# One transformer layer: feed-forward, linear attention and convolution, cross-attention, feed-forward

A Trainium2 kernel in Tile, and a series of changes to it. Each change is traced through the code, then its result is given.

The kernel keeps the activations transposed in eight `x` tiles and multiplies with operands split into a high and a low float32r part, three matmuls per product in `mm3`. Weights stream through `unit`: a DMA on the Sync queue into "raw", then a Scalar copy and a Vector subtract into "whi" and "wlo". Matmul results land in eight rotating PSUM banks, while most intermediate tiles share 44 slots under the tag "big". Small side jobs wait in the list `pend`, and `tick` issues one after each `mm3`; in the mixer, Python generators are stepped by hand with `next` to interleave gated linear attention, convolution and memory work. The order between engines comes from dependencies tracked per tile and per PSUM bank, and from slot releases.

## The inputs

The reference program's inputs, by name, type and shape:

~~~text
x: float32 [1, 512, 1024]
mem: float32 [1, 256, 1024]
ffn1_norm: float32 [1, 1024]
ffn1_w_gate: float32 [1, 1024, 2816]
ffn1_w_up: float32 [1, 1024, 2816]
ffn1_w_down: float32 [1, 2816, 1024]
mix_norm: float32 [1, 1024]
w_in: float32 [1, 1024, 3104]
gate_fwd_w: float32 [1, 16, 256]
gate_fwd_b: float32 [1, 256]
gate_bwd_w: float32 [1, 16, 256]
gate_bwd_b: float32 [1, 256]
gla_norm: float32 [1, 512]
conv_w: float32 [1, 3, 512]
conv_b: float32 [1, 512]
w_out: float32 [1, 1024, 1024]
xattn_norm: float32 [1, 1024]
mem_norm: float32 [1, 1024]
xattn_w_q: float32 [1, 1024, 1024]
xattn_w_kv: float32 [1, 1024, 2048]
xattn_w_o: float32 [1, 1024, 1024]
ffn2_norm: float32 [1, 1024]
ffn2_w_gate: float32 [1, 1024, 2816]
ffn2_w_up: float32 [1, 1024, 2816]
ffn2_w_down: float32 [1, 2816, 1024]
final_norm: float32 [1024]
~~~

## The kernel

This version passes the check below.

~~~python
from contextlib import ExitStack
import concourse.bass as bass
import concourse.tile as tile
from concourse import mybir
from concourse.masks import make_identity
from concourse._compat import with_exitstack
F32 = mybir.dt.float32
F32R = mybir.dt.float32r
I32 = mybir.dt.int32
AF = mybir.ActivationFunctionType
ALU = mybir.AluOpType
AX = mybir.AxisListType
P = 128
T = 512
D = 1024
KD = D // P
DFF = 2816
KF = DFF // P
NM = 256
EPS = 1e-6
H = 4
NCH = 8
WARM = 10
AHEAD = 150
@with_exitstack
def layer_kernel(ctx: ExitStack, tc: tile.TileContext, t: dict, outT: bass.AP):
    nc = tc.nc
    const = ctx.enter_context(tc.tile_pool(name="const", bufs=1))
    resid = ctx.enter_context(tc.tile_pool(name="resid", bufs=1))
    wpool = ctx.enter_context(tc.tile_pool(name="wpool", bufs=2))
    act = ctx.enter_context(tc.tile_pool(name="act", bufs=1))
    tmp = ctx.enter_context(tc.tile_pool(name="tmp", bufs=2))
    small = ctx.enter_context(tc.tile_pool(name="small", bufs=2))
    psum = ctx.enter_context(tc.tile_pool(name="psum", bufs=8, space=bass.MemoryType.PSUM))
    def after(later, earlier):
        tc.add_manual_dep(later.ins, earlier.ins.name,
                          mybir.DependencyInfo(mybir.DependencyClass.NoSync, mybir.DependencyReason.DATA),
                          reason="order of the activation tables")
    def bank(name):
        return psum.tile([P, T], F32, tag="bank", name=name)
    def big(name, dt=F32):
        return act.tile([P, T], dt, tag="big", name=name, bufs=44)
    def unit(src, n, name):
        raw = wpool.tile([P, n], F32, tag="raw", name=f"raw_{name}", bufs=4)
        hi = wpool.tile([P, n], F32R, tag="whi", name=f"whi_{name}", bufs=3)
        lo = wpool.tile([P, n], F32R, tag="wlo", name=f"wlo_{name}", bufs=3)
        if src is not None:
            with tc.high_priority(AHEAD):
                nc.sync.dma_start(raw, src)
                wsplit(raw, hi, lo, slice(0, n))
            return hi, lo
        return raw, hi, lo
    def wsplit(raw, hi, lo, c):
        nc.scalar.activation(hi[:, c], raw[:, c], AF.Copy)
        nc.vector.tensor_tensor(lo[:, c], raw[:, c], hi[:, c].bitcast(F32), ALU.subtract)
    def mm3(ps, whi, wlo, xhi, xlo, start, stop):
        nc.tensor.matmul(ps, lhsT=whi, rhs=xhi, start=start, stop=False)
        nc.tensor.matmul(ps, lhsT=whi, rhs=xlo, start=False, stop=False)
        nc.tensor.matmul(ps, lhsT=wlo, rhs=xhi, start=False, stop=stop)
        tick()
    pend = []
    def tick():
        if pend:
            pend.pop(0)()
    def flush():
        while pend:
            pend.pop(0)()
    def mm_cols(ps, w, x, ks, first=True, last=True, tok=slice(0, T)):
        whi, wlo = w
        for n, (kw, kx) in enumerate(ks):
            c = slice(kw * P, (kw + 1) * P)
            mm3(ps, whi[:, c], wlo[:, c], x[kx][0][:, tok], x[kx][1][:, tok],
                first and n == 0, last and n == len(ks) - 1)
    ALL = [(k, k) for k in range(KD)]
    ones = const.tile([P, P], F32, name="ones")
    nc.gpsimd.memset(ones, 1.0)
    mhalf8 = const.tile([P, 8], F32, name="mhalf")
    nc.gpsimd.memset(mhalf8, -0.5)
    mhalf = mhalf8[:, 0:4]
    first_table = small.tile([P, 4], F32, tag="warm", name="first_table", bufs=1)
    nc.scalar.activation(first_table, mhalf, AF.Silu)
    wps = bank("warm")
    for i in range(WARM):
        nc.tensor.matmul(wps[:, 0:P], lhsT=ones, rhs=ones, start=(i == 0), stop=(i == WARM - 1))
    onesr = const.tile([P, P], F32R, name="onesr")
    nc.scalar.activation(onesr, ones, AF.Copy)
    ident = const.tile([P, P], F32, name="ident")
    make_identity(nc, ident)
    gains = const.tile([P, 6, KD], F32, name="gains")
    headc = const.tile([P, 2 * H], F32, name="headc")
    convc = const.tile([P, 4, 4], F32, name="convc")
    G1, GMIX, GXA, GMEM, G2, GFIN = range(6)
    x = [resid.tile([P, T], F32, name=f"x{d}") for d in range(KD)]
    xs = [(resid.tile([P, T], F32R, name=f"xh{d}"), resid.tile([P, T], F32R, name=f"xl{d}"))
          for d in range(KD)]
    def split(src, hi, lo):
        nc.scalar.activation(hi, src, AF.Copy)
        nc.vector.tensor_tensor(lo, src, hi.bitcast(F32), ALU.subtract)
    def scaled_split(src, g, hi, lo):
        nc.scalar.activation(hi, src, AF.Copy, scale=g)
        nc.vector.scalar_tensor_tensor(lo, src, g, hi.bitcast(F32), ALU.mult, ALU.subtract)
    def rstd_tok(sq, n, width, name):
        ps = bank(f"rt_{name}")
        r = small.tile([P, n], F32, tag="rt", name=f"r_{name}", bufs=3)
        def one(i, m):
            nc.tensor.matmul(ps[:, i:i + 1], lhsT=sq[m][:, i * P:(i + 1) * P], rhs=ones[:, 0:1],
                             start=(i == 0 and m == 0), stop=(i == n - 1 and m == len(sq) - 1), skip_group_check=True)
        def rest():
            ms = small.tile([P, n], F32, tag="ms", name=f"ms_{name}")
            nc.vector.tensor_scalar(ms, ps[:, 0:n], 1.0 / width, EPS, ALU.mult, ALU.add)
            nc.gpsimd.tensor_tensor(r, ms, mhalf[:, 0:n], ALU.pow)
        todo = [[lambda i=i, m=m: one(i, m) for i in range(n)] for m in range(len(sq))]
        todo[-1].append(rest)
        return r, todo
    def spread(r, n, name, parts=2):
        flush()
        if parts == 1:
            ps = bank(f"sp_{name}")[:, 0:n * P]
            dg = tmp.tile([P, T], F32, tag="sq", name=f"dg_{name}", bufs=2)[:, 0:n * P]
            nc.vector.tensor_tensor(dg.rearrange("p (i c) -> p i c", c=P), ident.unsqueeze(1).broadcast_to([P, n, P]),
                                    r.unsqueeze(2).broadcast_to([P, n, P]), ALU.mult)
            nc.tensor.matmul(ps, lhsT=ones, rhs=dg, start=True, stop=True)
            return ps
        ps = bank(f"sp_{name}")[:, 0:n * P]
        rh = small.tile([P, n], F32R, tag="rh", name=f"rh_{name}")
        rl = small.tile([P, n], F32R, tag="rl", name=f"rl_{name}")
        nc.vector.tensor_copy(rh, r)
        nc.vector.tensor_tensor(rl, r, rh.bitcast(F32), ALU.subtract)
        for m, part in enumerate((rh, rl)):
            dg = tmp.tile([P, T], F32R, tag="sq", name=f"dg_{name}{m}", bufs=2)[:, 0:n * P]
            nc.vector.tensor_tensor(dg.rearrange("p (i c) -> p i c", c=P), ident.unsqueeze(1).broadcast_to([P, n, P]),
                                    part.bitcast(F32).unsqueeze(2).broadcast_to([P, n, P]), ALU.mult)
            nc.tensor.matmul(ps, lhsT=onesr, rhs=dg, start=(m == 0), stop=(m == 1))
        return ps
    class Norm:
        def __init__(self, gi, name):
            self.gi, self.name = gi, name
            self.ssq = tmp.tile([P, T], F32, tag="ssq", name=f"ssq_{name}", bufs=1)
        def scale(self, d):
            if self.gi != GFIN:
                scaled_split(x[d], gains[:, self.gi, d:d + 1], xs[d][0], xs[d][1])
        def square(self, d):
            if d == 0:
                nc.scalar.activation(self.ssq, x[d], AF.Square)
            else:
                sq = tmp.tile([P, T], F32, tag="sq", name=f"sq_{self.name}{d}", bufs=2)
                nc.scalar.activation(sq, x[d], AF.Square)
                nc.gpsimd.tensor_tensor(self.ssq, self.ssq, sq, ALU.add)
        def add(self, d):
            self.scale(d)
            self.square(d)
        def tok(self):
            self.r, todo = rstd_tok([self.ssq], 4, D, self.name)
            pend.extend(todo[0])
            return self.r
        def rows(self):
            ps = spread(self.r, 4, self.name)
            rstd = tmp.tile([P, T], F32, tag="rstd", name=f"rstd_{self.name}", bufs=1)
            nc.scalar.copy(rstd, ps)
            return rstd
    DOWN = ((0, 8), (8, 15), (15, KF))
    def first_units(wgu, norm):
        g, u = unit(None, D, "ga0"), unit(None, D, "ua0")
        for k in range(0, KD, 2):
            c = slice(k * P, (k + 2) * P)
            for d in (k, k + 1):
                nc.sync.dma_start(x[d], t["xT"][d * P:(d + 1) * P, :])
                if d == k:
                    nc.sync.dma_start(g[0][:, c], wgu[0, 0][:, c])
                else:
                    nc.sync.dma_start(u[0][:, c], wgu[0, 1][:, c])
        for k in range(0, KD, 2):
            c = slice(k * P, (k + 2) * P)
            norm.scale(k)
            wsplit(*g, c)
            wsplit(*u, c)
            norm.scale(k + 1)
        return g[1:], u[1:]
    def ffn(wgu, wd, norm, nxt, name, first=None):
        hs = []
        rstd = None
        def finish(f, pg, pu):
            a = tmp.tile([P, T], F32, tag="fa", name=f"fa_{name}{f}")
            nc.vector.tensor_tensor(a, pg, rstd, ALU.mult)
            s = tmp.tile([P, T], F32, tag="fs", name=f"fs_{name}{f}")
            nc.scalar.activation(s, a, AF.Silu)
            b = tmp.tile([P, T], F32, tag="fb", name=f"fb_{name}{f}")
            nc.vector.tensor_tensor(b, pu, rstd, ALU.mult)
            h = tmp.tile([P, T], F32, tag="fh", name=f"fh_{name}{f}")
            nc.gpsimd.tensor_tensor(h, s, b, ALU.mult)
            hh, hl = big(f"hh_{name}{f}", F32R), big(f"hl_{name}{f}", F32R)
            split(h, hh, hl)
            hs.append((hh, hl))
        waiting = []
        wait = 1 if first is None else 2
        for f in range(KF):
            pg, pu = bank(f"pg_{name}{f}"), bank(f"pu_{name}{f}")
            if f == 0 and first is not None:
                g, u = first
                for k in range(KD):
                    mm_cols(pg, g, xs, [(k, k)], k == 0, k == KD - 1)
                    mm_cols(pu, u, xs, [(k, k)], k == 0, k == KD - 1)
                for d in range(KD):
                    norm.square(d)
            else:
                if f == wait:
                    norm.tok()
                mm_cols(pg, unit(wgu[f, 0], D, f"g{name}{f}"), xs, ALL)
                flush()
                mm_cols(pu, unit(wgu[f, 1], D, f"u{name}{f}"), xs, ALL)
                if f == wait:
                    rstd = norm.rows()
            waiting.append((f, pg, pu))
            if rstd is not None:
                for w in waiting:
                    finish(*w)
                waiting = []
        for d in range(KD):
            us = [unit(wd[d, :, k0 * P:k1 * P], (k1 - k0) * P, f"d{name}{d}{k0}") for k0, k1 in DOWN]
            if nxt is None and d == KD - 1:
                finale(us, hs)
                return
            ps = bank(f"pd_{name}{d}")
            for u, (k0, k1) in zip(us, DOWN):
                mm_cols(ps, u, hs, [(k - k0, k) for k in range(k0, k1)], k0 == 0, k1 == KF)
            nc.vector.scalar_tensor_tensor(x[d], ps, 0.5, x[d], ALU.mult, ALU.add)
            (nxt or nf).add(d)
    def finale(us, hs):
        last = KD - 1
        half = T // 2
        toks = [slice(i * half, (i + 1) * half) for i in range(2)]
        sq = [tmp.tile([P, T], F32, tag="sq", name=f"sq_f{i}", bufs=2)[:, 0:half] for i in range(2)]
        parts = [rstd_tok([nf.ssq[:, tok], sq[i]], half // P, D, f"f{i}") for i, tok in enumerate(toks)]
        for i, tok in enumerate(toks):
            y = [tmp.tile([P, T], F32, tag=("fa", "fb", "fs", "fh")[d], name=f"y{d}_{i}") for d in range(KD // 2)]
            def gain(d, tok=tok, y=y):
                nc.scalar.activation(y[d // 2][:, (d % 2) * half:(d % 2 + 1) * half], x[d][:, tok], AF.Copy,
                                     scale=gains[:, GFIN, d:d + 1])
            def out(i=i, tok=tok, y=y):
                ps = spread(parts[i][0], half // P, f"f{i}", 1)
                for d in range(KD // 2):
                    nc.vector.tensor_tensor(y[d].rearrange("p (e c) -> p e c", c=half),
                                            y[d].rearrange("p (e c) -> p e c", c=half),
                                            ps.unsqueeze(1).broadcast_to([P, 2, half]), ALU.mult)
                    nc.sync.dma_start(outT[2 * d * P:2 * (d + 1) * P, tok].rearrange("(e p) c -> p e c", p=P),
                                      y[d].rearrange("p (e c) -> p e c", c=half))
            for d in range(last):
                gain(d)
            ps = bank(f"pd_f{i}")[:, 0:half]
            if i == 0:
                pend.extend([lambda: None] * 10 + parts[0][1][0] + parts[1][1][0])
            for u, (k0, k1) in zip(us, DOWN):
                mm_cols(ps, u, hs, [(k - k0, k) for k in range(k0, k1)], k0 == 0, k1 == KF, tok)
            nc.vector.scalar_tensor_tensor(x[last][:, tok], ps, 0.5, x[last][:, tok], ALU.mult, ALU.add)
            nc.vector.tensor_tensor(sq[i], x[last][:, tok], x[last][:, tok], ALU.mult)
            gain(last)
            if i == 0:
                pend.extend([lambda: None] * 3 + parts[0][1][1] + [lambda: None] * 7 + [out])
            else:
                flush()
                for f in parts[1][1][1]:
                    f()
                out()
    nc.scalar.dma_start(gains, t["gains"])
    n1 = Norm(G1, "n1")
    first = first_units(t["w1gu"], n1)
    nmix = Norm(GMIX, "nmix")
    ffn(t["w1gu"], t["w1d"], n1, nmix, "a", first)
    win = t["win"]
    NP = H // 2
    DIRS = range(2)
    nc.sync.dma_start(headc, t["headc"])
    nc.sync.dma_start(convc, t["convc"])
    gbias = const.tile([P, 2 * NP], F32, name="gbias")
    for r in DIRS:
        for hh in range(2):
            nc.sync.dma_start(gbias[hh * 64:(hh + 1) * 64, r * NP:(r + 1) * NP],
                              t["headc"][r * 64:(r + 1) * 64, hh:H:2])
    gatew = big("gatew")[0:32, :]
    for r in DIRS:
        nc.sync.dma_start(gatew[:, r * NP * P:(r + 1) * NP * P].rearrange("p (h c) -> p h c", c=64),
                          t["gatew"].rearrange("p (h r c) -> p r h c", r=2, c=64)[:, r])
    gh, gl = big("gh", F32R)[0:32, :], big("gl", F32R)[0:32, :]
    split(gatew, gh, gl)
    mraw = [big(f"mraw{i}") for i in range(KD // 2)]
    for i in range(KD // 2):
        nc.sync.dma_start(mraw[i], t["memT"][i])
    mf = const.tile([P, P], F32, name="mf")
    mb = const.tile([P, P], F32, name="mb")
    nc.gpsimd.memset(mf, 1.0)
    nc.gpsimd.memset(mb, 1.0)
    nc.gpsimd.affine_select(mf, mf, pattern=[[1, P]], compare_op=ALU.is_ge, fill=0.0, base=0, channel_multiplier=-1)
    nc.gpsimd.affine_select(mb, mb, pattern=[[-1, P]], compare_op=ALU.is_ge, fill=0.0, base=0, channel_multiplier=1)
    mdiag = const.tile([P, 2, 64], F32, name="mdiag")
    for r, mask in enumerate((mf, mb)):
        for p in range(2):
            blk = slice(p * 64, (p + 1) * 64)
            nc.vector.tensor_copy(mdiag[blk, r, :], mask[blk, blk])
    rst = [big(f"rst{r}") for r in DIRS]
    for r, first_of in enumerate((0, 63)):
        nc.gpsimd.memset(rst[r], 1.0)
        nc.gpsimd.memset(rst[r][:, first_of:T:64], 0.0)
    VK = {0: (256, 4), 1: (288, 3)}
    vps = {}
    def vz(part, at=None, then=None):
        width, per = VK[part]
        for i in range(4):
            if part == 0:
                if i % 2 == 0:
                    vb = bank(f"vps0{i}")
                vps[0, i] = vb[:, (i % 2) * width:(i % 2 + 1) * width]
            else:
                vps[1, i] = bank(f"vps1{i}")[:, 0:width]
        for j, src in enumerate(win[f"v{part}"]):
            n = min(per, KD - j * per)
            whi, wlo = unit(src[:, 0:n * width], n * width, f"wv{part}{j}")
            for kk in range(n):
                k = j * per + kk
                if k == at:
                    then()
                c = slice(kk * width, (kk + 1) * width)
                for i in range(4):
                    tk = slice(i * P, (i + 1) * P)
                    st = k == 0 and (part == 1 or i % 2 == 0)
                    for m, (xv, wv) in enumerate(((0, whi), (0, wlo), (1, whi))):
                        nc.tensor.matmul(vps[part, i], lhsT=xs[k][xv][:, tk], rhs=wv[:, c], start=st and m == 0,
                                         stop=(k == KD - 1 and m == 2), skip_group_check=True)
                    tick()
    vz(1, 4, nmix.tok)
    rtok = nmix.r
    v = [big(f"v{i}") for i in range(4)]
    zn = small.tile([P, 4, 32], F32, tag="zn", name="zn", bufs=1)
    flush()
    for i in range(4):
        nc.vector.tensor_scalar_mul(zn[:, i, :], vps[1, i][:, 256:288], rtok[:, i:i + 1])
    rstd = nmix.rows()
    for i in range(4):
        nc.vector.tensor_scalar_mul(v[i][:, 256:512], vps[1, i][:, 0:256], rtok[:, i:i + 1])
    q2 = [big(f"q2_{j}") for j in range(NP)]
    k2 = [big(f"k2_{j}") for j in range(NP)]
    def qk(dst, key, j, sc, between=None):
        ps = bank(f"{key}ps{j}")
        w = unit(win[key][j], D, f"w{key}{j}")
        mm_cols(ps, w, xs, ALL[:4], True, False)
        if between:
            between()
        mm_cols(ps, w, xs, ALL[4:], False, True)
        nc.vector.scalar_tensor_tensor(dst[j], ps, sc, rstd, ALU.mult, ALU.mult)
    zh = tmp.tile([32, T], F32R, tag="fa", name="zh")
    zl = tmp.tile([32, T], F32R, tag="fa", name="zl")
    def turn_z():
        zps = bank("zps")
        for i in range(4):
            nc.tensor.transpose(zps[0:32, i * P:(i + 1) * P], zn[:, i, :], ident)
        nc.scalar.copy(zh, zps[0:32, :])
        nc.vector.tensor_tensor(zl, zps[0:32, :], zh.bitcast(F32), ALU.subtract)
    GT = [(r, j) for j in range(NP) for r in DIRS]
    lgs, ts, lns = {}, {}, []
    def gates():
        for r, j in GT:
            ps = bank(f"gps{r}{j}")
            n = r * NP + j
            c = slice(n * P, (n + 1) * P)
            mm3(ps, gh[:, c], gl[:, c], zh, zl, True, True)
            ta = big(f"ta{r}{j}")
            nc.scalar.activation(ta, ps, AF.Abs, bias=gbias[:, n:n + 1])
            mn = big(f"mn{r}{j}")
            nc.vector.tensor_scalar(mn, ps, gbias[:, n:n + 1], 0.0, ALU.add, ALU.min)
            lgs[r, j] = mn
            ts[r, j] = ta
        exps = [nc.scalar.activation(ts[g], ts[g], AF.Exp, scale=-1.0) for g in GT]
        lns.extend(nc.scalar.activation(ts[g], ts[g], AF.Ln, bias=1.0) for g in GT)
        for ln in lns:
            for e in exps:
                after(ln, e)
        for g in GT:
            nc.vector.tensor_tensor(lgs[g], lgs[g], ts[g], ALU.subtract)
    qk(q2, "q", 0, 0.125, turn_z)
    qk(q2, "q", 1, 0.125, gates)
    qin, kin, kst, dec = {}, {}, {}, {}
    def gate(r, j):
        bc, lg = ts[r, j], lgs[r, j]
        if r == 0:
            nc.vector.tensor_tensor_scan(bc, rst[0], lg, 0.0, ALU.mult, ALU.add)
        else:
            nc.vector.tensor_tensor_scan(bc[:, ::-1], rst[1][:, ::-1], lg[:, ::-1], 0.0, ALU.mult, ALU.add)
        last_of = 63 if r == 0 else 0
        blh = small.tile([P, NCH], F32, tag="bl", name=f"bl{r}{j}", bufs=4)
        nc.vector.tensor_copy(blh, bc[:, last_of:T:64])
        nc.vector.tensor_tensor(lg.rearrange("p (n c) -> p n c", c=64), blh.unsqueeze(2).broadcast_to([P, NCH, 64]),
                                bc.rearrange("p (n c) -> p n c", c=64), ALU.subtract)
        dh = small.tile([P, NCH], F32, tag="dec", name=f"dec{r}{j}", bufs=4)
        e1 = big(f"e1{r}{j}")
        e = nc.scalar.activation(e1, bc, AF.Exp, scale=1.0 / 16.0)
        for ln in lns:
            after(e, ln)
        nc.scalar.activation(lg, lg, AF.Exp, scale=1.0 / 16.0)
        nc.scalar.activation(bc, bc, AF.Exp, scale=-1.0 / 16.0)
        nc.scalar.activation(dh, blh, AF.Exp, scale=1.0 / 16.0)
        dec[r, j] = dh
        nc.vector.tensor_tensor(lg, k2[j], lg, ALU.mult)
        kst[r, j] = lg
        nc.gpsimd.tensor_tensor(bc, k2[j], bc, ALU.mult)
        kin[r, j] = bc
        nc.gpsimd.tensor_tensor(e1, q2[j], e1, ALU.mult)
        qin[r, j] = e1
    qk(k2, "k", 0, 1.0)
    qk(k2, "k", 1, 1.0)
    gate(0, 0)
    vz(0)
    for i in range(4):
        nc.vector.tensor_scalar_mul(v[i][:, 0:256], vps[0, i], rtok[:, i:i + 1])
    gate(1, 0)
    ROWS = [slice(0, 64), slice(64, 128)]
    sr = []
    mixed = [None] * KD
    def gla(j):
        Ss = {}
        def S(r, rows, n):
            return Ss[r][n // 4][rows, (n % 4) * P:(n % 4 + 1) * P]
        for r in DIRS:
            tp = bank(f"tp{r}{j}")
            for i in range(4):
                nc.tensor.transpose(tp[:, i * P:(i + 1) * P], kst[r, j][:, i * P:(i + 1) * P], ident)
            kn = big(f"kn{r}{j}")
            nc.scalar.copy(kn, tp)
            Ss[r] = [big(f"S{r}{j}{i}") for i in range(2)]
            order = list(range(NCH)) if r == 0 else list(range(NCH))[::-1]
            nc.gpsimd.memset(S(r, slice(0, P), order[0]), 0.0)
            yield
            dS = [bank(f"dS{r}{j}{i}") for i in range(2)]
            for n in order:
                tk = ROWS[n % 2]
                for hh in range(2):
                    h = 2 * j + hh
                    nc.tensor.matmul(dS[n % 2][ROWS[hh], (n // 2) * P:(n // 2 + 1) * P],
                                     lhsT=kn[tk, (n // 2) * P + hh * 64:(n // 2) * P + (hh + 1) * 64],
                                     rhs=v[n // 2][tk, h * P:(h + 1) * P],
                                     start=n in order[:2], stop=n in order[-2:], skip_group_check=True)
            def ds(n):
                return dS[n % 2][:, (n // 2) * P:(n // 2 + 1) * P]
            full = slice(0, P)
            nc.vector.tensor_copy(S(r, full, order[1]), ds(order[0]))
            for a, b in zip(order[1:], order[2:]):
                nc.vector.scalar_tensor_tensor(S(r, full, b), S(r, full, a), dec[r, j][:, a:a + 1], ds(a),
                                               ALU.mult, ALU.add)
            yield
        aps = [bank(f"ap{j}{hh}") for hh in range(2)]
        both = []
        for hh in range(2):
            bt = big(f"both{j}{hh}")
            nc.gpsimd.memset(bt, 0.0)
            both.append(bt)
        HALF = T // 2
        for r in DIRS:
            for i in range(4):
                for p in range(2):
                    c = slice(i * P + p * 64, i * P + (p + 1) * 64)
                    for hh in range(2):
                        nc.tensor.matmul(aps[hh][ROWS[p], r * HALF + i * 64:r * HALF + (i + 1) * 64],
                                         lhsT=kin[r, j][ROWS[hh], c], rhs=qin[r, j][ROWS[hh], c],
                                         start=(r == 0 and i == 0), stop=(r == 1 and i == 3), skip_group_check=True)
        att = big(f"att{j}")
        for hh in range(2):
            nc.vector.copy_predicated(both[hh].rearrange("p (r i c) -> p r i c", r=2, c=64),
                                      mdiag.bitcast(I32).unsqueeze(2).broadcast_to([P, 2, 4, 64]),
                                      aps[hh].rearrange("p (r i c) -> p r i c", r=2, c=64))
            nc.vector.tensor_tensor(att[:, hh * HALF:(hh + 1) * HALF], both[hh][:, 0:HALF], both[hh][:, HALF:T],
                                    ALU.add)
        yield
        ops = [bank(f"ops{j}{p}") for p in range(2)]
        def oc(hh, i):
            return slice(hh * HALF + i * 64, hh * HALF + (i + 1) * 64)
        for i in range(4):
            for hh in range(2):
                h = 2 * j + hh
                for p in range(2):
                    nc.tensor.matmul(ops[p][:, oc(hh, i)], lhsT=v[i][ROWS[p], h * P:(h + 1) * P],
                                     rhs=att[ROWS[p], oc(hh, i)], start=(i == 0 and hh == 0), stop=False,
                                     skip_group_check=True)
        def states(same):
            for i in range(4):
                for r in DIRS:
                    for hh in range(2):
                        p = hh if same else 1 - hh
                        n = 2 * i + p
                        nc.tensor.matmul(ops[p][:, oc(hh, i)], lhsT=S(r, ROWS[hh], n),
                                         rhs=qin[r, j][ROWS[hh], n * 64:(n + 1) * 64], start=False,
                                         stop=(not same and i == 3 and r == 1), skip_group_check=True)
        states(True)
        seen = small.tile([P, 2], F32, tag="seen", name=f"seen{j}")
        for p in range(2):
            nc.vector.tensor_copy(seen[:, p:p + 1], ops[p][:, T - 1:T])
        yield
        states(False)
        os, sqs = [], []
        for hh in range(2):
            sq, o = big(f"osq{j}{hh}"), big(f"o{j}{hh}")
            for p in range(2):
                def tok_(t_):
                    return t_.rearrange("p (i q c) -> p i q c", q=2, c=64)[:, :, p, :]
                src = ops[p][:, hh * HALF:(hh + 1) * HALF].rearrange("p (i c) -> p i c", c=64)
                nc.scalar.activation(tok_(sq), src, AF.Square)
                nc.vector.tensor_tensor(tok_(o), src, tok_(sr[2 * j + hh]), ALU.mult)
            os.append(o)
            sqs.append(sq)
        yield
        rps = bank(f"rt_o{j}")
        r8 = small.tile([P, 8], F32, tag="rt", name=f"r_o{j}", bufs=3)
        def sums(hh, i):
            nc.tensor.matmul(rps[:, hh * 4 + i:hh * 4 + i + 1], lhsT=sqs[hh][:, i * P:(i + 1) * P],
                             rhs=ones[:, 0:1], start=(hh == 0 and i == 0), stop=(hh == 1 and i == 3),
                             skip_group_check=True)
        def roots():
            ms = small.tile([P, 8], F32, tag="ms", name=f"ms_o{j}")
            nc.vector.tensor_scalar(ms, rps[:, 0:8], 1.0 / P, EPS, ALU.mult, ALU.add)
            nc.gpsimd.tensor_tensor(r8, ms, mhalf8, ALU.pow)
        pend.extend([lambda hh=hh, i=i: sums(hh, i) for hh in range(2) for i in range(4)] + [roots])
        yield
        flush()
        rh = small.tile([P, 8], F32R, tag="rh", name=f"rh_o{j}")
        rl = small.tile([P, 8], F32R, tag="rl", name=f"rl_o{j}")
        nc.vector.tensor_copy(rh, r8)
        nc.vector.tensor_tensor(rl, r8, rh.bitcast(F32), ALU.subtract)
        dgs = []
        for hh in range(2):
            for m, part in enumerate((rh, rl)):
                dg = big(f"dg_o{j}{hh}{m}", F32R)
                nc.vector.tensor_tensor(dg.rearrange("p (i c) -> p i c", c=P),
                                        ident.unsqueeze(1).broadcast_to([P, 4, P]),
                                        part[:, hh * 4:hh * 4 + 4].bitcast(F32).unsqueeze(2).broadcast_to([P, 4, P]),
                                        ALU.mult)
                dgs.append(dg)
        yield
        for hh in range(2):
            h = 2 * j + hh
            ps = bank(f"sp_o{h}")
            for m in range(2):
                nc.tensor.matmul(ps, lhsT=onesr, rhs=dgs[2 * hh + m], start=(m == 0), stop=(m == 1))
            nc.vector.scalar_tensor_tensor(os[hh], os[hh], headc[:, H + h:H + h + 1], ps, ALU.mult, ALU.mult)
            ah, al = big(f"ah{h}", F32R), big(f"al{h}", F32R)
            split(os[hh], ah, al)
            mixed[h] = (ah, al)
        yield
    rstd2 = big("rstd2")
    nc.vector.tensor_tensor(rstd2, rstd, rstd, ALU.mult)
    def conv(j):
        cps = bank(f"cps{j}")
        mm_cols(cps, unit(win["c"][j], D, f"wc{j}"), xs, ALL)
        cs = tmp.tile([P, T], F32, tag="fa", name=f"cs{j}")
        nc.vector.tensor_tensor(cs, cps, rstd2, ALU.mult)
        yield
        xps = bank(f"xps{j}")
        mm_cols(xps, unit(win["x"][j], D, f"wx{j}"), xs, ALL)
        u = tmp.tile([P, T], F32, tag="fh", name=f"u{j}")
        nc.vector.tensor_tensor(u, xps, cs, ALU.mult)
        cv = tmp.tile([P, T], F32, tag="fb", name=f"cv{j}")
        nc.scalar.activation(cv, u, AF.Identity, scale=convc[:, j, 1:2], bias=convc[:, j, 3:4])
        nc.vector.scalar_tensor_tensor(cv[:, 1:T], u[:, 0:T - 1], convc[:, j, 0:1], cv[:, 1:T], ALU.mult, ALU.add)
        nc.vector.scalar_tensor_tensor(cv[:, 0:T - 1], u[:, 1:T], convc[:, j, 2:3], cv[:, 0:T - 1], ALU.mult, ALU.add)
        nc.gpsimd.tensor_tensor(cv, cv, rstd, ALU.mult)
        yield
        bps = bank(f"bps{j}")
        mm_cols(bps, unit(win["b"][j], D, f"wb{j}"), xs, ALL)
        bs = tmp.tile([P, T], F32, tag="fs", name=f"bs{j}")
        nc.vector.tensor_tensor(bs, bps, cv, ALU.mult)
        ch, cl = big(f"ch{j}", F32R), big(f"cl{j}", F32R)
        split(bs, ch, cl)
        mixed[4 + j] = (ch, cl)
        yield
    mem = {}
    def mem_squares():
        mssq = big("mssq")
        nc.scalar.activation(mssq, mraw[0], AF.Square)
        for i in range(1, KD // 2):
            sq = tmp.tile([P, T], F32, tag="sq", name=f"msq{i}", bufs=2)
            nc.scalar.activation(sq, mraw[i], AF.Square)
            nc.vector.tensor_tensor(mssq, mssq, sq, ALU.add)
        r_, todo = rstd_tok([mssq[:, 0:NM], mssq[:, NM:2 * NM]], 2, D, "mem")
        for part in todo:
            pend.extend(part)
        mem["r"] = r_
    def mem_rows():
        mem["rows"] = big("mr")[:, 0:NM]
        nc.scalar.copy(mem["rows"], spread(mem["r"], 2, "mem"))
    ms = []
    def mem_split(d):
        raw = mraw[d // 2][:, (d % 2) * NM:(d % 2 + 1) * NM]
        f = tmp.tile([P, T], F32, tag="fa", name=f"mf{d}")[:, 0:NM]
        nc.vector.scalar_tensor_tensor(f, raw, gains[:, GMEM, d:d + 1], mem["rows"], ALU.mult, ALU.mult)
        m2 = big(f"mem{d}", F32R)
        split(f, m2[:, 0:NM], m2[:, NM:2 * NM])
        ms.append(m2)
    def evict_split(ps, hi, lo):
        nc.scalar.activation(hi, ps, AF.Copy)
        nc.vector.tensor_tensor(lo, ps, hi.bitcast(F32), ALU.subtract)
    mk = []
    def mem_keys():
        for n in range(KD):
            ps = bank(f"mkps{n}")
            whi, wlo = unit(t["wk"][n], D, f"wk{n}")
            for k in range(KD):
                c = slice(k * P, (k + 1) * P)
                mm3(ps[:, 0:NM], whi[:, c], wlo[:, c], ms[k][:, 0:NM], ms[k][:, NM:2 * NM], k == 0, k == KD - 1)
            m2 = big(f"mk{n}", F32R)
            evict_split(ps[:, 0:NM], m2[:, 0:NM], m2[:, NM:2 * NM])
            mk.append(m2)
            yield
    mv = []
    def mem_values():
        mvp = [[bank(f"mvp{i}{c}") for c in range(2)] for i in range(2)]
        for k in range(KD):
            whi, wlo = unit(t["wv"][k], D, f"wmv{k}")
            for i in range(2):
                for c in range(2):
                    cs = slice(c * T, (c + 1) * T)
                    mh, ml = ms[k][:, i * P:(i + 1) * P], ms[k][:, NM + i * P:NM + (i + 1) * P]
                    nc.tensor.matmul(mvp[i][c], lhsT=mh, rhs=whi[:, cs], start=(k == 0), stop=False)
                    nc.tensor.matmul(mvp[i][c], lhsT=mh, rhs=wlo[:, cs], start=False, stop=False)
                    nc.tensor.matmul(mvp[i][c], lhsT=ml, rhs=whi[:, cs], start=False, stop=(k == KD - 1))
                    tick()
            if k < KD - 1:
                yield
        for i in range(2):
            row = []
            for c in range(2):
                vh, vl = big(f"mvh{i}{c}", F32R), big(f"mvl{i}{c}", F32R)
                evict_split(mvp[i][c], vh, vl)
                row.append((vh, vl))
            mv.append(row)
        yield
    def silu_r():
        for h in range(H):
            rps = bank(f"rps{h}")
            mm_cols(rps, unit(win["r"][h], D, f"wr{h}"), xs, ALL)
            a = tmp.tile([P, T], F32, tag="fa", name=f"ra{h}")
            nc.vector.tensor_tensor(a, rps, rstd, ALU.mult)
            s = big(f"rs{h}")
            nc.scalar.activation(s, a, AF.Silu)
            sr.append(s)
            yield
    def chain(gens):
        for g in gens:
            yield from g
    g0, g1 = gla(0), gla(1)
    cv = chain(conv(j) for j in range(4))
    rr, kk = silu_r(), mem_keys()
    next(cv)
    next(g0)
    next(cv)
    next(g0)
    gate(0, 1)
    next(g0)
    next(cv)
    next(g0)
    gate(1, 1)
    next(rr)
    next(g0)
    next(rr)
    mem_squares()
    next(cv)
    next(g0)
    next(cv)
    mem_rows()
    next(g0)
    next(g1)
    next(cv)
    next(g0)
    mem_split(0)
    mem_split(1)
    next(g1)
    next(rr)
    mem_split(2)
    mem_split(3)
    next(g0)
    next(g1)
    next(g1)
    next(rr)
    next(g0)
    mem_split(4)
    mem_split(5)
    next(g1)
    next(cv)
    next(g1)
    next(cv)
    next(g1)
    mem_split(6)
    mem_split(7)
    next(g1)
    for _ in range(3):
        next(kk)
    next(g1)
    next(kk)
    next(kk)
    next(g1)
    for _ in cv:
        pass
    for _ in kk:
        pass
    for _ in mem_values():
        pass
    def project(w, src, order, nxt, name):
        for d in range(KD):
            ps = bank(f"pp_{name}{d}")
            mm_cols(ps, unit(w[d], D, f"{name}{d}"), src, order)
            nc.vector.tensor_tensor(x[d], ps, x[d], ALU.add)
            nxt.add(d)
    nxa = Norm(GXA, "nxa")
    project(t["wout"], mixed, [(i, (i + 4) % KD) for i in range(KD)], nxa, "wo")
    sc = small.tile([P, 4], F32, tag="sc", name="sc", bufs=1)
    qx = []
    def queries(n):
        ps = bank(f"qxps{n}")
        mm_cols(ps, unit(t["wq"][n], D, f"wq{n}"), xs, ALL)
        qh, ql = big(f"qxh{n}", F32R), big(f"qxl{n}", F32R)
        nc.scalar.activation(qh, ps, AF.Copy)
        nc.vector.tensor_tensor(ql, ps, qh.bitcast(F32), ALU.subtract)
        qx.append((qh, ql))
    p_t = {}
    def scores(h):
        pe2 = [big(f"pe{h}{i}") for i in range(2)]
        p_t[h] = [pe2[i // 2][:, (i % 2) * NM:(i % 2 + 1) * NM] for i in range(4)]
        for i in range(4):
            sp = bank(f"sp{h}{i}")
            tk = slice(i * P, (i + 1) * P)
            for j in range(2):
                n = 2 * h + j
                kh, kl = mk[n][:, 0:NM], mk[n][:, NM:2 * NM]
                nc.tensor.matmul(sp[:, 0:NM], lhsT=qx[n][0][:, tk], rhs=kh, start=(j == 0), stop=False)
                nc.tensor.matmul(sp[:, 0:NM], lhsT=qx[n][0][:, tk], rhs=kl, start=False, stop=False)
                nc.tensor.matmul(sp[:, 0:NM], lhsT=qx[n][1][:, tk], rhs=kh, start=False, stop=(j == 1))
            pe = p_t[h][i]
            mx = small.tile([P, 1], F32, tag="mx", name=f"mx{h}{i}", bufs=4)
            nc.vector.reduce_max(mx, sp[:, 0:NM], AX.X)
            nb = small.tile([P, 1], F32, tag="nb", name=f"nb{h}{i}", bufs=4)
            nc.vector.scalar_tensor_tensor(nb, mx, -1.0, sc[:, i:i + 1], ALU.mult, ALU.mult)
            sm = small.tile([P, 1], F32, tag="sm", name=f"sm{h}{i}", bufs=4)
            nc.scalar.activation(pe, sp[:, 0:NM], AF.Exp, scale=sc[:, i:i + 1], bias=nb, accum_out=sm)
            ri = small.tile([P, 1], F32, tag="ri", name=f"ri{h}{i}", bufs=4)
            nc.vector.reciprocal(ri, sm)
            nc.vector.tensor_scalar_mul(pe, pe, ri)
    pts = {}
    def turn(h):
        pts[h] = []
        for m in range(2):
            tp = bank(f"xtp{h}{m}")
            for i in range(4):
                nc.tensor.transpose(tp[:, i * P:(i + 1) * P], p_t[h][i][:, m * P:(m + 1) * P], ident)
            ph, pl = big(f"pth{h}{m}", F32R), big(f"ptl{h}{m}", F32R)
            nc.scalar.activation(ph, tp, AF.Copy)
            nc.vector.tensor_tensor(pl, tp, ph.bitcast(F32), ALU.subtract)
            pts[h].append((ph, pl))
    xo = []
    def values(h):
        for j in range(2):
            n = 2 * h + j
            op = bank(f"xop{n}")
            for m in range(2):
                cs = slice((n % 4) * P, (n % 4 + 1) * P)
                vh, vl = mv[m][n // 4]
                mm3(op, vh[:, cs], vl[:, cs], pts[h][m][0], pts[h][m][1], m == 0, m == 1)
            oh, ol = big(f"xoh{n}", F32R), big(f"xol{n}", F32R)
            nc.scalar.activation(oh, op, AF.Copy)
            nc.vector.tensor_tensor(ol, op, oh.bitcast(F32), ALU.subtract)
            xo.append((oh, ol))
    queries(0)
    rx = nxa.tok()
    queries(1)
    nc.vector.tensor_scalar_mul(sc, rx, 1.0 / 16.0)
    for h in range(1, H):
        queries(2 * h)
        scores(h - 1)
        queries(2 * h + 1)
        turn(h - 1)
        if h > 1:
            values(h - 2)
    scores(H - 1)
    values(H - 2)
    n2 = Norm(G2, "n2")
    early = 2
    wo = []
    for d in range(early):
        wo.append((bank(f"pp_wx{d}"), unit(t["wxo"][d], D, f"wx{d}")))
        mm_cols(wo[d][0], wo[d][1], xo, ALL[:6], True, False)
    turn(H - 1)
    wo.append((bank(f"pp_wx{early}"), unit(t["wxo"][early], D, f"wx{early}")))
    mm_cols(wo[early][0], wo[early][1], xo, ALL[:6], True, False)
    values(H - 1)
    for d in range(KD):
        if d < len(wo):
            ps = wo[d][0]
            mm_cols(ps, wo[d][1], xo, ALL[6:], False, True)
        else:
            ps = bank(f"pp_wx{d}")
            mm_cols(ps, unit(t["wxo"][d], D, f"wx{d}"), xo, ALL)
        nc.vector.tensor_tensor(x[d], ps, x[d], ALU.add)
        n2.add(d)
    nf = Norm(GFIN, "nf")
    ffn(t["w2gu"], t["w2d"], n2, None, "b")
def _cols(w):
    k, n = w.shape
    return w.reshape(k // P, P, n // P, P).transpose(2, 1, 0, 3).reshape(n // P, P, k)
def _rows(w, g):
    k, n = w.shape
    return w.reshape(k // (P * g), g, P, n).transpose(0, 2, 1, 3).reshape(k // (P * g), P, g * n)
def _layout(i):
    import numpy as np
    a = {}
    a["xT"] = i["x"][0].T
    a["memT"] = i["mem"][0].T.reshape(KD // 2, 2, P, NM).transpose(0, 2, 1, 3).reshape(KD // 2, P, 2 * NM)
    g = [i["ffn1_norm"][0], i["mix_norm"][0], i["xattn_norm"][0], i["mem_norm"][0], i["ffn2_norm"][0], i["final_norm"]]
    a["gains"] = np.stack(g).reshape(6, KD, P).transpose(2, 0, 1)
    for n, f in (("1", "ffn1"), ("2", "ffn2")):
        a[f"w{n}gu"] = np.stack([_cols(i[f"{f}_w_gate"][0]), _cols(i[f"{f}_w_up"][0])], axis=1)
        a[f"w{n}d"] = _cols(i[f"{f}_w_down"][0])
    w = i["w_in"][0]
    a["win_q"], a["win_k"] = _cols(w[:, 0:256]), _cols(w[:, 256:512])
    a["win_r"] = _cols(w[:, 1024:1536])
    a["win_v0"] = _rows(w[:, 512:768], 4)
    vz = np.zeros((D + P, 288), w.dtype)
    vz[:D] = w[:, np.r_[768:1024, 1536:1568]]
    a["win_v1"] = _rows(vz, 3)
    a["win_b"], a["win_c"], a["win_x"] = (_cols(w[:, s:s + 512]) for s in (1568, 2080, 2592))
    gw = np.zeros((32, H, 2, 64), w.dtype)
    gw[0:16, :, 0, :] = i["gate_fwd_w"][0].reshape(16, H, 64)
    gw[16:32, :, 1, :] = i["gate_bwd_w"][0].reshape(16, H, 64)
    a["gatew"] = gw.reshape(32, H * P)
    gb = np.concatenate([i["gate_fwd_b"][0].reshape(H, 64), i["gate_bwd_b"][0].reshape(H, 64)], axis=1)
    a["headc"] = np.concatenate([gb.T, i["gla_norm"][0].reshape(H, P).T], axis=1)
    cv = np.concatenate([i["conv_w"][0], i["conv_b"]], axis=0)
    a["convc"] = cv.reshape(4, 4, P).transpose(2, 1, 0)
    a["wout"] = _cols(i["w_out"][0][np.r_[512:1024, 0:512]])
    a["wq"], a["wxo"] = _cols(i["xattn_w_q"][0]), _cols(i["xattn_w_o"][0])
    a["wk"], a["wv"] = _cols(i["xattn_w_kv"][0][:, :D]), _rows(i["xattn_w_kv"][0][:, D:], 1)
    return {k: np.ascontiguousarray(v) for k, v in a.items()}
def kernel(**inputs):
    import numpy as np
    import concourse.bacc as bacc
    from concourse.bass_utils import run_bass_kernel_spmd
    arrays = _layout({k: np.asarray(v) for k, v in inputs.items()})
    nc = bacc.Bacc("TRN2", target_bir_lowering=False, num_devices=1)
    aps = {n: nc.dram_tensor(f"in_{n}", a.shape, mybir.dt.from_np(a.dtype), kind="ExternalInput").ap()
           for n, a in arrays.items()}
    aps["win"] = {n[4:]: aps[n] for n in arrays if n.startswith("win_")}
    out = nc.dram_tensor("out_T", (D, T), F32, kind="ExternalOutput").ap()
    with tile.TileContext(nc) as tc:
        layer_kernel(tc, aps, out)
    r = run_bass_kernel_spmd(nc, [{f"in_{n}": a for n, a in arrays.items()}], core_ids=[0])
    return np.ascontiguousarray(r.results[0]["out_T"].T)[None]
~~~

## The check

Each version is built for the chip and then run in the instruction-level simulator with its race detector on. The run must end, and the outputs must be finite and agree with the reference within bounds. A version can fail by a data race (a PSUM bank conflict among them), a semaphore race, a deadlock, NaN or inf, wrong values, a read of memory that it has not written, or a refusal by the build. The simulator fills memory that was never written with NaN and refuses most reads of bytes that still belong to an earlier tile. Tile gives a tile its slot at its first write; tiles of one tag take their slots in the order in which the code first writes them, while other ready work may be reordered; a deadlock over slots is found when the kernel is built.

## Change 1, to the kernel above

~~~diff
--- before.py
+++ after.py
@@ -586,7 +586,7 @@
     ms = []
     def mem_split(d):
         raw = mraw[d // 2][:, (d % 2) * NM:(d % 2 + 1) * NM]
-        f = tmp.tile([P, T], F32, tag="fa", name=f"mf{d}")[:, 0:NM]
+        f = tmp.tile([P, T], F32, tag="sq", name=f"mf{d}", bufs=2)[:, 0:NM]
         nc.vector.scalar_tensor_tensor(f, raw, gains[:, GMEM, d:d + 1], mem["rows"], ALU.mult, ALU.mult)
         m2 = big(f"mem{d}", F32R)
         split(f, m2[:, 0:NM], m2[:, NM:2 * NM])
~~~

The scratch tile `f` in `mem_split` moves from tag "fa" to tag "sq" of `tmp`, again with two slots. Two things are to be checked: whether the "sq" tiles of `mem_squares` and `spread` just before can each finish their last read before a `mf` tile takes their slot, and whether the first-write orders of "sq" and of "fa", still used by `conv` and `silu_r`, leave no cycle of waits.

`mem_squares` writes `msq1` to `msq3` on "sq", and each is read once, by `nc.vector.tensor_tensor(mssq, mssq, sq, ALU.add)` in the same trip. `mem_rows` then calls `spread`, whose two `dg` tiles are read by the two matmuls into `ps`. The first `mf` write reads `mem["rows"]`, a copy of that `ps`, so its data already come after both last reads. Each `mf` tile has two readers, the Copy and the subtract of `split`, and both stand before the `mf` write two places on.

No `spread` is called between `mem_rows` and `project`, so `mf0` to `mf7` follow each other on "sq". On "fa" the order is `zh`, `zl`, `cs0`, `ra0`, `ra1`, `cs1`, `ra2`, `ra3`, `cs2`, `cs3`. Each `cs` is read by the `u` product one `conv` step later and each `ra` by its Silu, always before the tile two places on. The `m2` tiles need "big" slots, of which at most 36 of 44 are held from the first `next(cv)` up to the last `mem_split`. Every wait points to an earlier line, so no circle closes.

Verdict: it passes the check.

Result: the version passed the check.

## Change 2, on top of change 1

~~~diff
--- before.py
+++ after.py
@@ -40,13 +40,15 @@
         return psum.tile([P, T], F32, tag="bank", name=name)
     def big(name, dt=F32):
         return act.tile([P, T], dt, tag="big", name=name, bufs=44)
-    def unit(src, n, name):
+    def unit(src, n, name, behind=None):
         raw = wpool.tile([P, n], F32, tag="raw", name=f"raw_{name}", bufs=4)
         hi = wpool.tile([P, n], F32R, tag="whi", name=f"whi_{name}", bufs=3)
         lo = wpool.tile([P, n], F32R, tag="wlo", name=f"wlo_{name}", bufs=3)
         if src is not None:
             with tc.high_priority(AHEAD):
-                nc.sync.dma_start(raw, src)
+                i = nc.sync.dma_start(raw, src)
+                if behind is not None:
+                    after(i, behind)
                 wsplit(raw, hi, lo, slice(0, n))
             return hi, lo
         return raw, hi, lo
@@ -97,8 +99,9 @@
         nc.scalar.activation(hi, src, AF.Copy)
         nc.vector.tensor_tensor(lo, src, hi.bitcast(F32), ALU.subtract)
     def scaled_split(src, g, hi, lo):
-        nc.scalar.activation(hi, src, AF.Copy, scale=g)
+        i = nc.scalar.activation(hi, src, AF.Copy, scale=g)
         nc.vector.scalar_tensor_tensor(lo, src, g, hi.bitcast(F32), ALU.mult, ALU.subtract)
+        return i
     def rstd_tok(sq, n, width, name):
         ps = bank(f"rt_{name}")
         r = small.tile([P, n], F32, tag="rt", name=f"r_{name}", bufs=3)
@@ -138,13 +141,16 @@
             self.ssq = tmp.tile([P, T], F32, tag="ssq", name=f"ssq_{name}", bufs=1)
         def scale(self, d):
             if self.gi != GFIN:
-                scaled_split(x[d], gains[:, self.gi, d:d + 1], xs[d][0], xs[d][1])
-        def square(self, d):
+                self.scaled = scaled_split(x[d], gains[:, self.gi, d:d + 1], xs[d][0], xs[d][1])
+        def square(self, d, behind=None):
             if d == 0:
-                nc.scalar.activation(self.ssq, x[d], AF.Square)
+                i = nc.scalar.activation(self.ssq, x[d], AF.Square)
             else:
                 sq = tmp.tile([P, T], F32, tag="sq", name=f"sq_{self.name}{d}", bufs=2)
-                nc.scalar.activation(sq, x[d], AF.Square)
+                i = nc.scalar.activation(sq, x[d], AF.Square)
+            if behind is not None:
+                after(i, behind)
+            if d > 0:
                 nc.gpsimd.tensor_tensor(self.ssq, self.ssq, sq, ALU.add)
         def add(self, d):
             self.scale(d)
@@ -165,10 +171,8 @@
             c = slice(k * P, (k + 2) * P)
             for d in (k, k + 1):
                 nc.sync.dma_start(x[d], t["xT"][d * P:(d + 1) * P, :])
-                if d == k:
-                    nc.sync.dma_start(g[0][:, c], wgu[0, 0][:, c])
-                else:
-                    nc.sync.dma_start(u[0][:, c], wgu[0, 1][:, c])
+                w, n = (g, 0) if d == k else (u, 1)
+                norm.landed = nc.sync.dma_start(w[0][:, c], wgu[0, n][:, c])
         for k in range(0, KD, 2):
             c = slice(k * P, (k + 2) * P)
             norm.scale(k)
@@ -201,13 +205,14 @@
                     mm_cols(pg, g, xs, [(k, k)], k == 0, k == KD - 1)
                     mm_cols(pu, u, xs, [(k, k)], k == 0, k == KD - 1)
                 for d in range(KD):
-                    norm.square(d)
+                    norm.square(d, norm.scaled)
             else:
                 if f == wait:
                     norm.tok()
-                mm_cols(pg, unit(wgu[f, 0], D, f"g{name}{f}"), xs, ALL)
+                behind = norm.landed if f == 1 and first is not None else None
+                mm_cols(pg, unit(wgu[f, 0], D, f"g{name}{f}", behind), xs, ALL)
                 flush()
-                mm_cols(pu, unit(wgu[f, 1], D, f"u{name}{f}"), xs, ALL)
+                mm_cols(pu, unit(wgu[f, 1], D, f"u{name}{f}", behind), xs, ALL)
                 if f == wait:
                     rstd = norm.rows()
             waiting.append((f, pg, pu))
@@ -426,7 +431,6 @@
             nc.scalar.copy(kn, tp)
             Ss[r] = [big(f"S{r}{j}{i}") for i in range(2)]
             order = list(range(NCH)) if r == 0 else list(range(NCH))[::-1]
-            nc.gpsimd.memset(S(r, slice(0, P), order[0]), 0.0)
             yield
             dS = [bank(f"dS{r}{j}{i}") for i in range(2)]
             for n in order:
@@ -651,43 +655,41 @@
     next(g0)
     gate(0, 1)
     next(g0)
+    mem_squares()
     next(cv)
     next(g0)
     gate(1, 1)
     next(rr)
-    next(g0)
-    next(rr)
-    mem_squares()
-    next(cv)
-    next(g0)
-    next(cv)
     mem_rows()
-    next(g0)
-    next(g1)
-    next(cv)
     next(g0)
     mem_split(0)
     mem_split(1)
-    next(g1)
     next(rr)
     mem_split(2)
     mem_split(3)
-    next(g0)
+    next(cv)
+    next(g0)
+    for d in range(4, KD):
+        mem_split(d)
+    next(cv)
+    next(g0)
+    next(g0)
+    next(g1)
+    next(cv)
     next(g1)
     next(g1)
     next(rr)
-    next(g0)
-    mem_split(4)
-    mem_split(5)
-    next(g1)
+    next(g1)
+    next(rr)
+    next(g1)
+    next(g0)
     next(cv)
     next(g1)
+    next(g0)
     next(cv)
     next(g1)
-    mem_split(6)
-    mem_split(7)
-    next(g1)
-    for _ in range(3):
+    next(g1)
+    for _ in range(4):
         next(kk)
     next(g1)
     next(kk)
~~~

The change orders the second weight loads and the first squares behind `norm.landed` and `norm.scaled`, drops the memset of `S` at `order[0]`, and rearranges the driver's steps. Two things are to be checked: whether the new `next` order puts `sr` and `mem["rows"]` ahead of their readers within the 44 "big" slots, and whether every column of `S` that `states` reads has been written.

`mem_squares` queues five closures, and the eight ticks of the next `conv` step issue them before `mem_rows()`; every `mem_split` follows that call. The first two `next(rr)` fill `sr[0]` and `sr[1]` before the seventh `next(g0)`, which reads them, and the other two come before the seventh `next(g1)`. At most 33 "big" tiles of 44 are live in these steps. The first place holds.

For `r` = 0, `order` runs from 0 to 7. The copy writes block `order[1]` and the loop writes blocks `order[2:]`, so blocks 1 to 7 are written. Block 0, columns 0:128 of the tile `S000`, had only the memset as its writer. For `r` = 1 the same holds of block 7.

`states(True)` begins with `i` = 0, `r` = 0, `hh` = 0, hence `p` = 0 and `n` = 0. Its first matmul takes `lhsT=S(r, ROWS[hh], n)`, partitions 0:64 of the unwritten block. The first `ffn` filled all 44 slots with `hh` and `hl` tiles, so the block still holds an earlier tile's bytes. A chip would add their product to `ops[0]` where a zero state belongs.

Verdict: it reads memory that it has not written, or goes out of bounds.

Result: the version read memory that it had not written, or went out of bounds.

~~~text
RuntimeError: Attempt to read data for sbuf tensor S000_3129 (id: 475) accessed memory that's potentially conflicting with
  - hl_a14_1323 (line 42, id: 233)
~~~

## Change 3, to the kernel above

~~~diff
--- before.py
+++ after.py
@@ -478,21 +478,23 @@
                     nc.tensor.matmul(ops[p][:, oc(hh, i)], lhsT=v[i][ROWS[p], h * P:(h + 1) * P],
                                      rhs=att[ROWS[p], oc(hh, i)], start=(i == 0 and hh == 0), stop=False,
                                      skip_group_check=True)
-        def states(same):
+        last = []
+        for same in (True, False):
+            now = []
             for i in range(4):
                 for r in DIRS:
                     for hh in range(2):
                         p = hh if same else 1 - hh
                         n = 2 * i + p
-                        nc.tensor.matmul(ops[p][:, oc(hh, i)], lhsT=S(r, ROWS[hh], n),
-                                         rhs=qin[r, j][ROWS[hh], n * 64:(n + 1) * 64], start=False,
-                                         stop=(not same and i == 3 and r == 1), skip_group_check=True)
-        states(True)
-        seen = small.tile([P, 2], F32, tag="seen", name=f"seen{j}")
-        for p in range(2):
-            nc.vector.tensor_copy(seen[:, p:p + 1], ops[p][:, T - 1:T])
-        yield
-        states(False)
+                        now.append(nc.tensor.matmul(ops[p][:, oc(hh, i)], lhsT=S(r, ROWS[hh], n),
+                                                    rhs=qin[r, j][ROWS[hh], n * 64:(n + 1) * 64], start=False,
+                                                    stop=(not same and i == 3 and r == 1), skip_group_check=True))
+            for m in now[:2]:
+                for e in last:
+                    tc.add_manual_dep(m.ins, e.ins.name,
+                                      mybir.DependencyInfo(mybir.DependencyClass.Sync, mybir.DependencyReason.DATA),
+                                      reason="the other row tile of this bank")
+            last = now[-2:]
         os, sqs = [], []
         for hh in range(2):
             sq, o = big(f"osq{j}{hh}"), big(f"o{j}{hh}")
@@ -676,14 +678,12 @@
     next(g1)
     next(g1)
     next(rr)
-    next(g0)
     mem_split(4)
     mem_split(5)
     next(g1)
     next(cv)
     next(g1)
     next(cv)
-    next(g1)
     mem_split(6)
     mem_split(7)
     next(g1)
~~~

The `seen` copies and one yield leave `gla`, manual Sync dependencies now join the two passes of state matmuls, and the driver drops one `next` per generator. Two things are to be checked: whether every second-pass matmul starts only after the other row tile's writes to its `ops` bank have completed, and whether the remaining `next` calls finish `mixed` and find `sr` filled when `gla` reads it.

The `att` matmuls and the first pass feed `ops[0]` only from partitions 0:64 and `ops[1]` only from 64:128, since the `att` operands take `ROWS[p]` and in the first pass `p` equals `hh`. The second pass swaps them. The first pass ends with `i` = 3, `r` = 1, `hh` = 1, which writes columns 448:512 of `ops[1]` from `ROWS[1]`. The second begins with `i` = 0, `r` = 0, `hh` = 0, which writes columns 0:64 of `ops[1]` from `ROWS[0]`.

The removed `seen` copies read both banks on VectorE between the passes. The four manual edges join PE to PE, where the queue already gives that order, and put no completion wait between the two. The Trainium skill, "TensorE: Matmul & The Clock Gate", has row tiles start about 4 ns apart and run together. By "PSUM — Partial Sum Buffer", two row tiles of one tiling mode writing one bank and quadrant at once collide, and PSUM is to be guarded by bank and quadrant, not by address. The first swapped matmul meets the last unswapped one in `ops[1]`.

The driver is in order: nine yields meet nine `next` calls per generator, and each sixth step, which reads two entries of `sr`, comes after the `next(rr)` calls that fill them. The collision alone breaks the version.

Verdict: it fails with a data race.

Result: the version failed with a data race.

~~~text
PsumBankConflict: PSUM bank conflict (core 0): PE WRITE(ops01_3460) and the earlier PE WRITE(ops01_3460) both use PSUM bank 4, partitions 0-31, and nothing orders them: the earlier instruction is PE instruction #2162 and engine PE is only synchronized with PE instructions through #2102. PSUM collision: two Tensor Engine matmuls from different row tiles (stationary operands at SBUF partitions 64 and 0, tiling mode 64x128) write the same PSUM bank quadrant (partitions 0-127 and 0-127) without ordering. The PE array runs different row tiles of one tiling mode concurrently; on trn2 this is NRT error 1004 (PSUM_COLLISION) at 4 or more fp32 columns per matmul and silently wrong sums at 1-2 columns. Order the two with a semaphore wait, or put them on different banks. (neuron-cc's scheduler fences such pairs, in a pass concourse does not run; Tile serializes the accesses to each PSUM bank.)
[cut]
~~~

## Change 4, on top of change 1

~~~diff
--- before.py
+++ after.py
@@ -577,8 +577,7 @@
             nc.scalar.activation(sq, mraw[i], AF.Square)
             nc.vector.tensor_tensor(mssq, mssq, sq, ALU.add)
         r_, todo = rstd_tok([mssq[:, 0:NM], mssq[:, NM:2 * NM]], 2, D, "mem")
-        for part in todo:
-            pend.extend(part)
+        pend.extend([lambda: None] * (KD + 2) + [f for part in todo for f in part])
         mem["r"] = r_
     def mem_rows():
         mem["rows"] = big("mr")[:, 0:NM]
@@ -651,6 +650,7 @@
     next(g0)
     gate(0, 1)
     next(g0)
+    mem_squares()
     next(cv)
     next(g0)
     gate(1, 1)
~~~

The change puts `KD + 2` empty entries ahead of the memory sums in `pend` and adds a `mem_squares` call after the third `next(g0)`, keeping the later call. Two things are to be checked: whether the tiles of both calls get their "big", "sq", "rt" and "bank" slots without a cycle of waits, and whether `mem_rows` reads a `mem["r"]` whose sums and power have been issued.

Each call of `mem_squares` makes its own `mssq`, `ps` and `r`, and its closures hold those. The first `mssq` is written with at most 29 "big" tiles live of 44 until it is released, and the second with 27. Each `msq` on "sq" is read by the add in its own trip. On "rt", three slots serve `r_nmix`, already read out, then the first memory `r`, which has no reader, then the second. The first `rt_mem` bank shares PSUM with `rps0`; the second stands beside two `ops` banks and `xps1`, four of eight. Every release lies on an earlier line than the write that needs it.

A call queues 10 empty entries, four sums and `rest`, 15 in all. After the first call the last step of `conv(0)` ticks eight times, and the first `next(rr)` drains the other seven. After the second call, the first two steps of `conv(1)` give 16 ticks, so all 15 are issued before `mem_rows()`. `mem["r"]` is then the second tile, computed from the same `mraw`, with its `pow` already issued, and `spread` reads it as an ordinary tracked dependency.

Verdict: it passes the check.

Result: the version passed the check.

## Change 5, on top of change 1

~~~diff
--- before.py
+++ after.py
@@ -40,13 +40,15 @@
         return psum.tile([P, T], F32, tag="bank", name=name)
     def big(name, dt=F32):
         return act.tile([P, T], dt, tag="big", name=name, bufs=44)
-    def unit(src, n, name):
+    def unit(src, n, name, behind=None):
         raw = wpool.tile([P, n], F32, tag="raw", name=f"raw_{name}", bufs=4)
         hi = wpool.tile([P, n], F32R, tag="whi", name=f"whi_{name}", bufs=3)
         lo = wpool.tile([P, n], F32R, tag="wlo", name=f"wlo_{name}", bufs=3)
         if src is not None:
             with tc.high_priority(AHEAD):
-                nc.sync.dma_start(raw, src)
+                i = nc.sync.dma_start(raw, src)
+                if behind is not None:
+                    after(i, behind)
                 wsplit(raw, hi, lo, slice(0, n))
             return hi, lo
         return raw, hi, lo
@@ -97,8 +99,9 @@
         nc.scalar.activation(hi, src, AF.Copy)
         nc.vector.tensor_tensor(lo, src, hi.bitcast(F32), ALU.subtract)
     def scaled_split(src, g, hi, lo):
-        nc.scalar.activation(hi, src, AF.Copy, scale=g)
+        i = nc.scalar.activation(hi, src, AF.Copy, scale=g)
         nc.vector.scalar_tensor_tensor(lo, src, g, hi.bitcast(F32), ALU.mult, ALU.subtract)
+        return i
     def rstd_tok(sq, n, width, name):
         ps = bank(f"rt_{name}")
         r = small.tile([P, n], F32, tag="rt", name=f"r_{name}", bufs=3)
@@ -138,13 +141,16 @@
             self.ssq = tmp.tile([P, T], F32, tag="ssq", name=f"ssq_{name}", bufs=1)
         def scale(self, d):
             if self.gi != GFIN:
-                scaled_split(x[d], gains[:, self.gi, d:d + 1], xs[d][0], xs[d][1])
-        def square(self, d):
+                self.scaled = scaled_split(x[d], gains[:, self.gi, d:d + 1], xs[d][0], xs[d][1])
+        def square(self, d, behind=None):
             if d == 0:
-                nc.scalar.activation(self.ssq, x[d], AF.Square)
+                i = nc.scalar.activation(self.ssq, x[d], AF.Square)
             else:
                 sq = tmp.tile([P, T], F32, tag="sq", name=f"sq_{self.name}{d}", bufs=2)
-                nc.scalar.activation(sq, x[d], AF.Square)
+                i = nc.scalar.activation(sq, x[d], AF.Square)
+            if behind is not None:
+                after(i, behind)
+            if d > 0:
                 nc.gpsimd.tensor_tensor(self.ssq, self.ssq, sq, ALU.add)
         def add(self, d):
             self.scale(d)
@@ -165,10 +171,8 @@
             c = slice(k * P, (k + 2) * P)
             for d in (k, k + 1):
                 nc.sync.dma_start(x[d], t["xT"][d * P:(d + 1) * P, :])
-                if d == k:
-                    nc.sync.dma_start(g[0][:, c], wgu[0, 0][:, c])
-                else:
-                    nc.sync.dma_start(u[0][:, c], wgu[0, 1][:, c])
+                w, n = (g, 0) if d == k else (u, 1)
+                norm.landed = nc.sync.dma_start(w[0][:, c], wgu[0, n][:, c])
         for k in range(0, KD, 2):
             c = slice(k * P, (k + 2) * P)
             norm.scale(k)
@@ -201,13 +205,14 @@
                     mm_cols(pg, g, xs, [(k, k)], k == 0, k == KD - 1)
                     mm_cols(pu, u, xs, [(k, k)], k == 0, k == KD - 1)
                 for d in range(KD):
-                    norm.square(d)
+                    norm.square(d, norm.scaled)
             else:
                 if f == wait:
                     norm.tok()
-                mm_cols(pg, unit(wgu[f, 0], D, f"g{name}{f}"), xs, ALL)
+                behind = norm.landed if f == 1 and first is not None else None
+                mm_cols(pg, unit(wgu[f, 0], D, f"g{name}{f}", behind), xs, ALL)
                 flush()
-                mm_cols(pu, unit(wgu[f, 1], D, f"u{name}{f}"), xs, ALL)
+                mm_cols(pu, unit(wgu[f, 1], D, f"u{name}{f}", behind), xs, ALL)
                 if f == wait:
                     rstd = norm.rows()
             waiting.append((f, pg, pu))
@@ -426,7 +431,6 @@
             nc.scalar.copy(kn, tp)
             Ss[r] = [big(f"S{r}{j}{i}") for i in range(2)]
             order = list(range(NCH)) if r == 0 else list(range(NCH))[::-1]
-            nc.gpsimd.memset(S(r, slice(0, P), order[0]), 0.0)
             yield
             dS = [bank(f"dS{r}{j}{i}") for i in range(2)]
             for n in order:
@@ -484,9 +488,11 @@
                     for hh in range(2):
                         p = hh if same else 1 - hh
                         n = 2 * i + p
+                        if n == (0, NCH - 1)[r]:
+                            continue
                         nc.tensor.matmul(ops[p][:, oc(hh, i)], lhsT=S(r, ROWS[hh], n),
                                          rhs=qin[r, j][ROWS[hh], n * 64:(n + 1) * 64], start=False,
-                                         stop=(not same and i == 3 and r == 1), skip_group_check=True)
+                                         stop=(not same and i == 3), skip_group_check=True)
         states(True)
         seen = small.tile([P, 2], F32, tag="seen", name=f"seen{j}")
         for p in range(2):
@@ -515,7 +521,8 @@
             ms = small.tile([P, 8], F32, tag="ms", name=f"ms_o{j}")
             nc.vector.tensor_scalar(ms, rps[:, 0:8], 1.0 / P, EPS, ALU.mult, ALU.add)
             nc.gpsimd.tensor_tensor(r8, ms, mhalf8, ALU.pow)
-        pend.extend([lambda hh=hh, i=i: sums(hh, i) for hh in range(2) for i in range(4)] + [roots])
+        pend.extend([lambda: None] * 3 + [lambda hh=hh, i=i: sums(hh, i) for hh in range(2) for i in range(4)]
+                    + [roots])
         yield
         flush()
         rh = small.tile([P, 8], F32R, tag="rh", name=f"rh_o{j}")
@@ -651,43 +658,41 @@
     next(g0)
     gate(0, 1)
     next(g0)
+    mem_squares()
     next(cv)
     next(g0)
     gate(1, 1)
     next(rr)
-    next(g0)
-    next(rr)
-    mem_squares()
-    next(cv)
-    next(g0)
-    next(cv)
     mem_rows()
-    next(g0)
-    next(g1)
-    next(cv)
     next(g0)
     mem_split(0)
     mem_split(1)
-    next(g1)
     next(rr)
     mem_split(2)
     mem_split(3)
-    next(g0)
+    next(cv)
+    next(g0)
+    for d in range(4, KD):
+        mem_split(d)
+    next(cv)
+    next(g0)
+    next(g0)
+    next(g1)
+    next(cv)
     next(g1)
     next(g1)
     next(rr)
-    next(g0)
-    mem_split(4)
-    mem_split(5)
-    next(g1)
+    next(g1)
+    next(rr)
+    next(g1)
+    next(g0)
     next(cv)
     next(g1)
+    next(g0)
     next(cv)
     next(g1)
-    mem_split(6)
-    mem_split(7)
-    next(g1)
-    for _ in range(3):
+    next(g1)
+    for _ in range(4):
         next(kk)
     next(g1)
     next(kk)
~~~

The change orders early loads and squares, drops the `S` memset and the matmuls on the initial states, pads `pend` in `gla`, and rearranges the driver. Two things are to be checked: whether the skip in `states` covers exactly the unwritten columns of `S` and leaves the sums in `ops` complete, and whether the new order meets every reader of `sr` and `mem["rows"]` within 44 "big" slots.

The copy writes block `order[1]` of `S` and the loop `order[2:]`, so block 0 stays unwritten for `r` = 0 and block 7 for `r` = 1. `(0, NCH - 1)[r]` names these two. Over both passes 4 of 32 matmuls go, each on a zero state. The `att` matmuls write every column of `ops`, so no sum lacks a term. `ops[0]` now gets `stop` twice; the Trainium skill, "PSUM — Partial Sum Buffer", gives that flag no effect. The `seen` copies still read both banks between the passes, and dependencies go by bank.

`mem_squares` queues five closures, issued by the eight ticks of the next `conv` step, before `mem_rows()`. The seventh step of each generator, which reads two entries of `sr`, comes after the `next(rr)` calls that fill them. At the seventh `next(g0)` the live "big" tiles are 4 `v`, 8 `mem`, 8 gate products, 4 `S`, 4 `osq` and `o`, 2 `rs`, `ch0`, `cl0` and `rstd2`: 33, the peak of these steps. `mem_values` ends within 40. The new `after` edges point to earlier lines, the last load and the last scale.

Verdict: it passes the check.

Result: the version passed the check.
